# Reordering around the key and value projections: memory-output products, late query squares and the staging of the gate weights

A Trainium2 kernel in Tile, reviewed for correctness before it was run.

## The reference

~~~python
import jax, jax.numpy as jnp
from jax import lax
import numpy as np
D_MODEL = 1024
BATCH = 1
SEQ = 1024
DEPTH = 1
MEM_LEN = 256
HEAD_DIM = 64
NSA_HEADS = 8
NSA_GROUPS = 2
NSA_HPG = NSA_HEADS // NSA_GROUPS
NSA_WIDTH = NSA_HEADS * HEAD_DIM
KV_WIDTH = NSA_GROUPS * HEAD_DIM
CMP_BLOCK = 32
CMP_STRIDE = 16
CMP_HIDDEN = 256
SLC_BLOCK = 64
SLC_TOPK = 16
WINDOW = 512
NSA_Q_BLOCK = 64
FORCE = 1e6
CONV_WIDTH = 512
CONV_KSIZE = 31
MEM_HEADS = 4
MEM_HEAD_DIM = 128
MEM_WIDTH = MEM_HEADS * MEM_HEAD_DIM
N_BRANCH = 3
D_FF = -(-8 * D_MODEL // (3 * 256)) * 256
IN_COLS = NSA_WIDTH + 6 * KV_WIDTH + 3 * NSA_HEADS + 2 * CONV_WIDTH + MEM_WIDTH + N_BRANCH * D_MODEL
RMS_EPS = 1e-6
LN_EPS = 1e-5
kernel_name = "nsa_conformer_memxattn_gated_hybrid"
def rms_norm(x, g):
    xf = x.astype(jnp.float32)
    y = xf * lax.rsqrt(jnp.mean(xf * xf, axis=-1, keepdims=True) + RMS_EPS)
    return (y * g.astype(jnp.float32)).astype(x.dtype)
def layer_norm(x, g, b):
    xf = x.astype(jnp.float32)
    mu = jnp.mean(xf, axis=-1, keepdims=True)
    var = jnp.mean(jnp.square(xf - mu), axis=-1, keepdims=True)
    y = (xf - mu) * lax.rsqrt(var + LN_EPS) * g.astype(jnp.float32) + b.astype(jnp.float32)
    return y.astype(x.dtype)
def masked_softmax(s, mask):
    s = jnp.where(mask, s.astype(jnp.float32), -jnp.inf)
    m = jnp.max(s, axis=-1, keepdims=True)
    m = jnp.where(jnp.isfinite(m), m, 0.0)
    e = jnp.exp(s - m)
    den = jnp.sum(e, axis=-1, keepdims=True)
    return e / jnp.where(den > 0, den, 1.0)
def compress_blocks(kv, pos, w1, w2):
    b, g, s, dh = kv.shape
    chunks = kv.reshape(b, g, s // CMP_STRIDE, CMP_STRIDE, dh)
    blocks = jnp.concatenate([chunks[:, :, :-1], chunks[:, :, 1:]], axis=3)
    blocks = (blocks + pos).reshape(b, g, blocks.shape[2], CMP_BLOCK * dh)
    return jax.nn.gelu(blocks @ w1) @ w2
def nsa_attention(q, kc, vc, ks, vs, kw, vw, gate):
    b, g, hpg, s, dh = q.shape
    n_c = kc.shape[2]
    n_sel = ks.shape[2]
    topk = min(SLC_TOPK, n_sel)
    ratio = SLC_BLOCK // CMP_STRIDE
    scale = dh ** -0.5
    qb_len = NSA_Q_BLOCK
    cmp_end = jnp.arange(n_c) * CMP_STRIDE + CMP_BLOCK - 1
    sel_ids = jnp.arange(n_sel)
    bi = jnp.arange(b)[:, None, None, None]
    gi = jnp.arange(g)[None, :, None, None]
    def block(qb):
        q0 = qb * qb_len
        t = q0 + jnp.arange(qb_len)
        qq = lax.dynamic_slice_in_dim(q, q0, qb_len, axis=3) * scale
        gg = lax.dynamic_slice_in_dim(gate, q0, qb_len, axis=3)
        s_c = jnp.einsum('bghqd,bgcd->bghqc', qq, kc)
        p_c = masked_softmax(s_c, cmp_end[None, :] <= t[:, None])
        o_c = jnp.einsum('bghqc,bgcd->bghqd', p_c.astype(vc.dtype), vc)
        imp = jnp.sum(p_c, axis=2)
        imp = jnp.pad(imp, ((0, 0), (0, 0), (0, 0), (1, ratio * (n_sel + 1) - n_c - 1)))
        rows = imp.reshape(b, g, qb_len, n_sel + 1, ratio)
        imp_s = jnp.sum(rows[..., :-1, :], axis=-1) + rows[..., 1:, 0]
        cur = t // SLC_BLOCK
        forced = (sel_ids[None, :] == 0) | (sel_ids[None, :] == cur[:, None]) | (sel_ids[None, :] == cur[:, None] - 1)
        future = sel_ids[None, :] * SLC_BLOCK > t[:, None]
        imp_s = jnp.where(forced, FORCE, jnp.where(future, -FORCE, imp_s))
        _, idx = lax.top_k(imp_s, topk)
        k_g = ks[bi, gi, idx]
        v_g = vs[bi, gi, idx]
        tok = idx[..., None] * SLC_BLOCK + jnp.arange(SLC_BLOCK)
        s_s = jnp.einsum('bghqd,bgqkld->bghqkl', qq, k_g).reshape(b, g, hpg, qb_len, topk * SLC_BLOCK)
        m_s = (tok <= t[:, None, None]).reshape(b, g, 1, qb_len, topk * SLC_BLOCK)
        p_s = masked_softmax(s_s, m_s).reshape(b, g, hpg, qb_len, topk, SLC_BLOCK)
        o_s = jnp.einsum('bghqkl,bgqkld->bghqd', p_s.astype(v_g.dtype), v_g)
        kwb = lax.dynamic_slice_in_dim(kw, q0, WINDOW + qb_len, axis=2)
        vwb = lax.dynamic_slice_in_dim(vw, q0, WINDOW + qb_len, axis=2)
        pos = q0 - WINDOW + jnp.arange(WINDOW + qb_len)
        diff = t[:, None] - pos[None, :]
        m_w = (diff >= 0) & (diff < WINDOW) & (pos[None, :] >= 0)
        s_w = jnp.einsum('bghqd,bgkd->bghqk', qq, kwb)
        p_w = masked_softmax(s_w, m_w)
        o_w = jnp.einsum('bghqk,bgkd->bghqd', p_w.astype(vwb.dtype), vwb)
        return gg[..., 0:1] * o_c + gg[..., 1:2] * o_s + gg[..., 2:3] * o_w
    out = lax.map(block, jnp.arange(s // qb_len))
    out = jnp.transpose(out, (1, 0, 4, 2, 3, 5))
    return out.reshape(b, s, g * hpg * dh)
def hybrid_layer(x, mem, norm_mix, w_in, nsa_qk_norm, cmp_pos, cmp_w1, cmp_w2, w_nsa_out,
                 conv_w, conv_b, conv_ln_g, conv_ln_b, w_conv_out, norm_mem, w_mem_kv,
                 mem_qk_norm, w_mem_out, w_out, norm_ffn, w_gate, w_up, w_down):
    b, s, _ = x.shape
    xn = rms_norm(x, norm_mix)
    proj = xn @ w_in
    sizes = [NSA_WIDTH, 6 * KV_WIDTH, 3 * NSA_HEADS, 2 * CONV_WIDTH, MEM_WIDTH, N_BRANCH * D_MODEL]
    points = [int(p) for p in np.cumsum(sizes)[:-1]]
    q_nsa, kv_nsa, g_nsa, conv_in, q_mem, g_merge = jnp.split(proj, points, axis=-1)
    def heads(t_, n):
        return jnp.transpose(t_.reshape(b, s, n, HEAD_DIM), (0, 2, 1, 3))
    q = rms_norm(heads(q_nsa, NSA_HEADS), nsa_qk_norm[0]).reshape(b, NSA_GROUPS, NSA_HPG, s, HEAD_DIM)
    k_c, v_c, k_s, v_s, k_w, v_w = [heads(t_, NSA_GROUPS) for t_ in jnp.split(kv_nsa, 6, axis=-1)]
    kc = rms_norm(compress_blocks(k_c, cmp_pos[0], cmp_w1[0], cmp_w2[0]), nsa_qk_norm[1])
    vc = compress_blocks(v_c, cmp_pos[1], cmp_w1[1], cmp_w2[1])
    n_sel = s // SLC_BLOCK
    ks = rms_norm(k_s, nsa_qk_norm[2]).reshape(b, NSA_GROUPS, n_sel, SLC_BLOCK, HEAD_DIM)
    vs = v_s.reshape(b, NSA_GROUPS, n_sel, SLC_BLOCK, HEAD_DIM)
    pad = ((0, 0), (0, 0), (WINDOW, 0), (0, 0))
    kw = jnp.pad(rms_norm(k_w, nsa_qk_norm[3]), pad)
    vw = jnp.pad(v_w, pad)
    gate = jnp.transpose(jax.nn.sigmoid(g_nsa).reshape(b, s, NSA_GROUPS, NSA_HPG, 3), (0, 2, 3, 1, 4))
    o_nsa = nsa_attention(q, kc, vc, ks, vs, kw, vw, gate)
    br_nsa = o_nsa @ w_nsa_out
    a, ag = jnp.split(conv_in, 2, axis=-1)
    u = a * jax.nn.sigmoid(ag)
    u = jnp.pad(u, ((0, 0), (CONV_KSIZE - 1, 0), (0, 0)))
    u = lax.conv_general_dilated(u, conv_w, (1,), 'VALID', dimension_numbers=('NWC', 'WIO', 'NWC'),
                                 feature_group_count=CONV_WIDTH) + conv_b
    u = jax.nn.silu(layer_norm(u, conv_ln_g, conv_ln_b))
    br_conv = u @ w_conv_out
    qm = rms_norm(q_mem.reshape(b, s, MEM_HEADS, MEM_HEAD_DIM), mem_qk_norm[0])
    kvm = rms_norm(mem, norm_mem) @ w_mem_kv
    km, vm = jnp.split(kvm, 2, axis=-1)
    km = rms_norm(km.reshape(b, -1, MEM_HEADS, MEM_HEAD_DIM), mem_qk_norm[1])
    vm = vm.reshape(b, -1, MEM_HEADS, MEM_HEAD_DIM)
    s_m = jnp.einsum('bshd,bmhd->bhsm', qm, km).astype(jnp.float32) * (MEM_HEAD_DIM ** -0.5)
    p_m = jax.nn.softmax(s_m, axis=-1)
    o_m = jnp.einsum('bhsm,bmhd->bshd', p_m.astype(vm.dtype), vm).reshape(b, s, MEM_WIDTH)
    br_mem = o_m @ w_mem_out
    gm = jax.nn.sigmoid(g_merge).reshape(b, s, N_BRANCH, D_MODEL)
    merged = gm[:, :, 0] * br_nsa + gm[:, :, 1] * br_conv + gm[:, :, 2] * br_mem
    h = x + merged @ w_out
    hn = rms_norm(h, norm_ffn)
    return h + (jax.nn.silu(hn @ w_gate) * (hn @ w_up)) @ w_down
def setup_inputs(seed: int = 0) -> dict:
    key = jax.random.key(seed)
    k = jax.random.split(key, 24)
    f32 = jnp.float32
    L = DEPTH
    def nrm(kk, shape, fan_in):
        return jax.random.normal(kk, shape, f32) * (fan_in ** -0.5)
    def gain(kk, shape):
        return 1.0 + 0.02 * jax.random.normal(kk, shape, f32)
    def small(kk, shape):
        return 0.01 * jax.random.normal(kk, shape, f32)
    return {
        "x": jax.random.normal(k[0], (BATCH, SEQ, D_MODEL), f32),
        "mem": jax.random.normal(k[1], (BATCH, MEM_LEN, D_MODEL), f32),
        "norm_mix": gain(k[2], (L, D_MODEL)),
        "w_in": nrm(k[3], (L, D_MODEL, IN_COLS), D_MODEL),
        "nsa_qk_norm": gain(k[4], (L, 4, HEAD_DIM)),
        "cmp_pos": 2.0 * small(k[5], (L, 2, CMP_BLOCK, HEAD_DIM)),
        "cmp_w1": nrm(k[6], (L, 2, CMP_BLOCK * HEAD_DIM, CMP_HIDDEN), CMP_BLOCK * HEAD_DIM),
        "cmp_w2": nrm(k[7], (L, 2, CMP_HIDDEN, HEAD_DIM), CMP_HIDDEN),
        "w_nsa_out": nrm(k[8], (L, NSA_WIDTH, D_MODEL), NSA_WIDTH),
        "conv_w": nrm(k[9], (L, CONV_KSIZE, 1, CONV_WIDTH), CONV_KSIZE),
        "conv_b": small(k[10], (L, CONV_WIDTH)),
        "conv_ln_g": gain(k[11], (L, CONV_WIDTH)),
        "conv_ln_b": small(k[12], (L, CONV_WIDTH)),
        "w_conv_out": nrm(k[13], (L, CONV_WIDTH, D_MODEL), CONV_WIDTH),
        "norm_mem": gain(k[14], (L, D_MODEL)),
        "w_mem_kv": nrm(k[15], (L, D_MODEL, 2 * MEM_WIDTH), D_MODEL),
        "mem_qk_norm": gain(k[16], (L, 2, MEM_HEAD_DIM)),
        "w_mem_out": nrm(k[17], (L, MEM_WIDTH, D_MODEL), MEM_WIDTH),
        "w_out": nrm(k[18], (L, D_MODEL, D_MODEL), D_MODEL),
        "norm_ffn": gain(k[19], (L, D_MODEL)),
        "w_gate": nrm(k[20], (L, D_MODEL, D_FF), D_MODEL),
        "w_up": nrm(k[21], (L, D_MODEL, D_FF), D_MODEL),
        "w_down": nrm(k[22], (L, D_FF, D_MODEL), D_FF),
    }
def reference(x, mem, norm_mix, w_in, nsa_qk_norm, cmp_pos, cmp_w1, cmp_w2, w_nsa_out,
              conv_w, conv_b, conv_ln_g, conv_ln_b, w_conv_out, norm_mem, w_mem_kv,
              mem_qk_norm, w_mem_out, w_out, norm_ffn, w_gate, w_up, w_down):
    h = x
    for l in range(DEPTH):
        h = hybrid_layer(h, mem, norm_mix[l], w_in[l], nsa_qk_norm[l], cmp_pos[l], cmp_w1[l], cmp_w2[l],
                         w_nsa_out[l], conv_w[l], conv_b[l], conv_ln_g[l], conv_ln_b[l], w_conv_out[l],
                         norm_mem[l], w_mem_kv[l], mem_qk_norm[l], w_mem_out[l], w_out[l], norm_ffn[l],
                         w_gate[l], w_up[l], w_down[l])
    return h
_drawn_inputs = setup_inputs
def setup_inputs(seed=0):
    import zlib
    import numpy as np
    out = dict(_drawn_inputs(seed))
    spreads = {}
    factors = {'norm_mix': 6.408,
     'nsa_qk_norm': 8.0,
     'cmp_pos': 31.723,
     'conv_b': 39.999,
     'conv_ln_g': 32.906,
     'conv_ln_b': 182.206,
     'norm_mem': 8.0,
     'mem_qk_norm': 8.0,
     'norm_ffn': 14.336}
    for name, (base, spread) in spreads.items():
        noise = np.random.default_rng([zlib.crc32(name.encode()), seed]).standard_normal(out[name].shape)
        drawn = base * np.exp(spread * noise) if base else spread * noise
        out[name] = __import__('jax').numpy.asarray(drawn.astype(out[name].dtype))
    for name, factor in factors.items():
        out[name] = (out[name] * factor).astype(out[name].dtype)
    return out
~~~

## The kernel before

This version passed the check below.

Parts that the change does not touch are left out, as marked.

~~~python
from contextlib import ExitStack
import concourse.bass as bass
import concourse.tile as tile
from concourse import mybir
from concourse.masks import make_identity
from concourse._compat import with_exitstack
F32 = mybir.dt.float32
F32R = mybir.dt.float32r
BF16 = mybir.dt.bfloat16
AF = mybir.ActivationFunctionType
OP = mybir.AluOpType
AX = mybir.AxisListType
PSUM = bass.MemoryType.PSUM
DRAM = bass.MemoryType.DRAM
P = 128
S = 1024
D = 1024
NT = S // P
KT = D // P
FF = 2816
MEM = 256
NEG = -1.0e30
BIG = 3.0e38
RMS_EPS = 1e-6
LN_EPS = 1e-5
C_Q, C_KC, C_VC, C_KV, C_G, C_A, C_AG, C_QM, C_GM = 0, 512, 640, 768, 1280, 1304, 1816, 2328, 2840
TAPS = 31
FILL, TAP = 2000000, 1000000
ORDER = mybir.DependencyInfo(mybir.DependencyClass.NoSync, mybir.DependencyReason.DATA)
N_EARLY = 12
WB, SPREAD = 6, 84
TAP_LEAD = 12
N_MAIN, N_W, N_F = 16, 3, 2
# ... lines 34 to 38 left out
):
# ... lines 40 to 43 left out
    cp = ctx.enter_context(tc.tile_pool(name="consts", bufs=1))
    slabs = ctx.enter_context(tc.tile_pool(name="slabs", bufs=N_MAIN))
    wsp = ctx.enter_context(tc.tile_pool(name="wsp", bufs=N_W))
    wfp = ctx.enter_context(tc.tile_pool(name="wfp", bufs=N_F))
    stage = ctx.enter_context(tc.tile_pool(name="stage", bufs=2))
    t4p = ctx.enter_context(tc.tile_pool(name="t4p", bufs=4))
    t2p = ctx.enter_context(tc.tile_pool(name="t2p", bufs=6))
    fstp = ctx.enter_context(tc.tile_pool(name="fstp", bufs=1))
    fzp = ctx.enter_context(tc.tile_pool(name="fzp", bufs=2))
    smp = ctx.enter_context(tc.tile_pool(name="smp", bufs=12))
    cnt = [3, 2, 2]
    psp = [ctx.enter_context(tc.tile_pool(name=f"psp{i}", bufs=c, space=PSUM)) for i, c in enumerate(cnt)]
    pfp = ctx.enter_context(tc.tile_pool(name="pfp", bufs=8 - sum(cnt), space=PSUM))
    drp = ctx.enter_context(tc.tile_pool(name="drp", bufs=1, space=DRAM))
    count = [0]
    def nm(s):
        count[0] += 1
        return f"{s}_{count[0]}"
    def slab(shape, dt=F32R):
        return slabs.tile([P] + shape, dt, tag="slab", name=nm("slab"))
    def wslab(shape, dt=F32R):
        return wsp.tile([P] + shape, dt, tag="wsl", name=nm("wsl"))
    def fslab(shape, dt=F32R):
        return wfp.tile([P] + shape, dt, tag="fsl", name=nm("fsl"))
# ... lines 68 to 71 left out
    def t4(shape, dt=F32):
        return t4p.tile([P] + shape, dt, tag="t4", name=nm("t4"))
    def t2(shape, dt=F32, p=P):
        return t2p.tile([p] + shape, dt, tag="t2", name=nm("t2"))
    def small(n):
        if n > 8:
            return smp.tile([P, n], F32, tag="smw", name=nm("smw"), bufs=3)
        return smp.tile([P, n], F32, tag="sm", name=nm("sm"))
    order = [i for j in range(max(cnt)) for i, c in enumerate(cnt) if j < c]
    def bank(shape, dt=F32, p=P, at=None):
# ... lines 82 to 84 left out
        return psp[at].tile([p] + shape, dt, tag=f"ps{at}", name=nm("ps"))
    def fbank(shape, dt=F32, p=P):
        return pfp.tile([p] + shape, dt, tag="pf", name=nm("pf"))
# ... lines 88 to 91 left out
    def const(shape, dt, name, p=P):
        return cp.tile([p] + shape, dt, tag=name, name=name)
# ... lines 94 to 101 left out
    def sub(eng, o, a, b):
        eng.tensor_tensor(o, a, b, op=OP.subtract)
    def split(hi, lo, src, eng=None):
        m = nc.scalar.copy(hi, src)
        return m, (eng or nc.vector).tensor_tensor(lo, src, hi.bitcast(F32), op=OP.subtract)
# ... lines 107 to 113 left out
    products = []
    def mm(o, a, b, start, stop):
        m = nc.tensor.matmul(o, a, b, start=start, stop=stop)
        n = 1
# ... lines 118 to 161 left out
    pd = drp.tile([2, 4, 2, 4, 32, 4, P], F32, tag="pd", name="pd")
    zd = drp.tile([3, KT, P, S], F32, tag="zd", name="zd")
    ud = drp.tile([4, P, S], F32, tag="ud", name="ud")
    od = drp.tile([4, P, S], F32, tag="od", name="od")
    md = drp.tile([4, P, 2, S], F32, tag="md", name="md")
    qraw = drp.tile([2, NT, P, 512], F32, tag="qraw", name="qraw")
    qt_m = drp.tile([NT, 4, 32, 4, P], F32, tag="qt_m", name="qt_m")
    qt_n = drp.tile([NT, 2, 2, 32, 4, P], F32, tag="qt_n", name="qt_n")
    gcol = const([2 * KT], F32, "gcol")
    def follow(m, i, why):
        tc.add_manual_dep(m.ins, i.name, ORDER, reason=why)
# ... lines 173 to 180 left out
    def turn_pair(src, g0, dests, after=None):
        for kp in range(4):
# ... lines 183 to 187 left out
            for kk in range(2):
                los.append(nc.vector.scalar_tensor_tensor(lo[:, kk], b[:, kk], g[kk], hi[:, kk].bitcast(F32),
                                                          op0=OP.mult, op1=OP.subtract).ins)
    def turned_pair(js, kp, after=None, at=None):
        b = bank([2, 256], at=at)
        for kk in range(2):
            k = 2 * kp + kk
            for tt in range(2):
                m = nc.tensor.transpose(b[:, kk, tt * P:(tt + 1) * P], js[tt][:, k * P:(k + 1) * P], ident)
                if after is not None:
                    follow(m, after, "tiles by turns with products")
        return b
    XN = [[None] * 4 for _ in range(2)]
    def xn(hl, k, half, a=0, b=512):
        return XN[half][k // 2][:, hl, k % 2, a:b]
    def rows2(src, r0):
        xs = slab([2, D], F32)
# ... lines 205 to 210 left out
    def turn_x(tp):
        half, q = tp // 2, tp % 2
        if q == 0:
            for kp in range(4):
                XN[half][kp] = slab([2, 2, 512])
        turn_pair(xin[tp], 0, lambda kp: tuple(XN[half][kp][:, hl, :, q * 256:(q + 1) * 256] for hl in range(2)),
                  products[-12 if tp == 1 else -1][0] if tp else None)
    def unit(src, shape, alloc=wslab, eng=None, load=False, after=None):
        if alloc is fslab:
            st = fstp.tile([P] + shape, F32, tag="fst", name=nm("fst"))
        else:
            st = stage.tile([P] + shape, F32, tag="st", name=nm("st"))
        ld = nc.sync.dma_start(st, src)
        w = alloc([2] + shape)
        m, part = split(w[:, 0], w[:, 1], st, eng)
        lows.append(part.ins)
        if after is not None:
            follow(m, after, "weights' cast behind attention's")
        return (w, ld.ins) if load else w
# ... lines 230 to 235 left out
    def chan_proj(w, half, act=xn, n=P, alloc=bank):
        o = alloc([512])
        for k in range(KT):
            mm3(o[:n], w[:, 0, k, :], w[:, 1, k, :], act(0, k, half), act(1, k, half), k == 0, k == KT - 1)
        return o
    def tok_proj(ws, tp, act=xn, alloc=bank, between=None):
        o = alloc([2, 256])
        for tt in range(2):
            if tt == 1 and between is not None:
                between()
            t = 2 * tp + tt
            half, a = t // 4, (t % 4) * P
            for k in range(KT):
                w = ws[k // 4]
                mm3(o[:, tt, :], act(0, k, half, a, a + P), act(1, k, half, a, a + P), w[:, 0, k % 4, :],
                    w[:, 1, k % 4, :], k == 0, k == KT - 1)
        return o
    def wide_unit(w, c0, u, alloc=wslab, eng=None):
        st = stage.tile([P, 2, 512], F32, tag="st", name=nm("st"))
        nc.sync.dma_start(st, wide_rows(w, c0, u))
        if alloc is t4:
            w_ = (t4([2, 512], F32R), t4([2, 512], F32R))
        else:
            w_ = alloc([2, 2, 512])
            w_ = (w_[:, 0], w_[:, 1])
        split(w_[0], w_[1], st, eng)
        return w_
    def wide_rows(w, c0, u):
        return w[u * 256:(u + 1) * 256, c0:c0 + 512].rearrange("(k p) c -> p k c", p=P)
    def wide_proj(ws, t):
        o = bank([512])
        half, a = t // 4, (t % 4) * P
        if t == 0 and len(products) == 0:
            for k0 in (0, 4):
                for hx, hw in ((0, 0), (1, 0), (0, 1)):
                    for k in range(k0, k0 + 4):
                        mm(o, xn(hx, k, half, a, a + P), ws[k // 2][hw][:, k % 2, :], k + hx + hw == 0,
                           k == KT - 1 and hw == 1)
            return o
        for k in range(KT):
            hi, lo = ws[k // 2]
            mm3(o, xn(0, k, half, a, a + P), xn(1, k, half, a, a + P), hi[:, k % 2, :], lo[:, k % 2, :], k == 0, k == KT - 1)
        return o
    def queries(ws, t, j, stat):
        h = stat.shape[2]
        ps = wide_proj(ws, t)
        raw, sq = t2([512]), t2([h, 512 // h])
        m = nc.scalar.copy(raw, ps)
        if j == 0:
            follow(m, roots[-1], "behind the next rows' roots")
        nc.sync.dma_start(qraw[j, t], raw)
        nc.scalar.activation(sq, ps.rearrange("p (h d) -> p h d", h=h), AF.Square)
        nc.vector.tensor_reduce(stat[:, t, :], sq, axis=AX.X, op=OP.add)
    def stat_rms(stat, after=None):
        m = nc.scalar.activation(stat, stat, AF.Sqrt, scale=stat.shape[2] / 512.0, bias=RMS_EPS)
        if after is not None:
            follow(m, after, "roots behind the exponentials")
        nc.vector.reciprocal(stat, stat)
    def square_fetch(j, t, bufs):
        nc.sync.dma_start(bufs[0], qraw[j, t])
        return bufs
    def square_queries(j, t, stat, after=None, bufs=None):
        h = stat.shape[2]
        raw, sq = bufs or square_fetch(j, t, (t2([512]), t2([512])))
        v = raw.rearrange("p (h d) -> p h d", h=h)
        m = nc.gpsimd.tensor_tensor(v, v, stat[:, t, :, None].to_broadcast([P, h, 512 // h]), op=OP.mult)
        if after is not None:
            follow(m, after, "scaled behind the memory values' parts")
        if j == 0:
            nc.vector.transpose(sq.rearrange("p (c h s) -> p h c s", c=4, h=4),
                                raw.rearrange("p (h c s) -> p h c s", h=4, c=4))
            o = qt_m[t].rearrange("c r a x -> r c a x")
        else:
            for g in range(2):
                nc.vector.transpose(sq.rearrange("p (g c h s) -> p g h c s", g=2, c=2, h=4)[:, g],
                                    raw.rearrange("p (g h c s) -> p g h c s", g=2, h=4, c=2)[:, g])
            o = qt_n[t].rearrange("g c r a x -> r (g c) a x")
        for a in range(4):
            nc.sync.dma_start(o[:, :, a], sq[32 * a:32 * a + 32].rearrange("p (c x) -> p c x", c=4))
    def heads_norm(v, qn, highs=None, others=None):
        a, h, d = v.shape[1:]
        sq = t2([a, h, d])
        m = nc.scalar.activation(sq, v, AF.Square)
        if highs:
            highs()
        ss = small(a * h)
        nc.vector.tensor_reduce(ss, sq.rearrange("p a h d -> p (a h) d"), axis=AX.X, op=OP.add)
        if others:
            others()
        r = recip_rms(ss, d, RMS_EPS, a * h)
        rb = r.rearrange("p (a h) -> p a h", a=a)[:, :, :, None].to_broadcast([P, a, h, d])
        nc.vector.tensor_tensor(qn, v, rb, op=OP.mult)
        return m.ins
    def gain_mul(t, g):
        a, h, d = t.shape[1:]
        nc.vector.tensor_tensor(t, t, g[:, None, None, :].to_broadcast([P, a, h, d]), op=OP.mult)
    xin = [slab([2, D], F32)]
    for tt in range(2):
        nc.sync.dma_start(xin[0][:, tt, :], x[tt * P:(tt + 1) * P, :])
    rows = t2([P], p=2 * KT)
    nc.sync.dma_start(rows[:KT, :], norm_mix.rearrange("o (k p) -> (o k) p", p=P))
    nc.sync.dma_start(rows[KT:, :], norm_mem.rearrange("o (k p) -> (o k) p", p=P))
    b = bank([2 * KT])
    nc.tensor.transpose(b, rows, ident[:2 * KT, :2 * KT])
    nc.vector.tensor_copy(gcol, b)
    ws = [wide_unit(w_in, C_QM, u, alloc=slab, eng=e) for u, e in enumerate((nc.vector, nc.gpsimd))]
    raw_w = [t4([2, 512]) for _ in range(2)]
    for u in range(2):
        nc.sync.dma_start(raw_w[u], wide_rows(w_in, C_QM, 2 + u))
    xin += [rows2(x, tp * 256) for tp in range(1, 4)]
    nc.sync.dma_start(gm, mem_qk_norm.to_broadcast([P, 2, P]))
    nc.gpsimd.tensor_tensor(gm[:, 1, :], gm[:, 1, :], gm[:, 0, :], op=OP.mult)
    nc.gpsimd.tensor_scalar(gm[:, 1, :], gm[:, 1, :], float(P) ** -0.5, None, op0=OP.mult)
    rows_x(0)
    turn_x(0)
    for raw, eng in zip(raw_w, (nc.gpsimd, nc.vector)):
        w_ = slab([2, 2, 512])
        m = nc.vector.tensor_copy(w_[:, 0], raw)
        follow(m, los[3], "behind the first tiles' parts")
        part = eng.tensor_tensor(w_[:, 1], raw, w_[:, 0].bitcast(F32), op=OP.subtract)
        if eng is nc.vector:
            follow(part, los[7], "behind the first tiles' parts")
        ws.append((w_[:, 0], w_[:, 1]))
    rows_x(1)
# ... lines 360 to 365 left out
    stat_rms(rqm)
    nc.sync.dma_start(gn, nsa_qk_norm.to_broadcast([P, 4, 64]))
    nc.vector.tensor_tensor(gn[:, 1:4, :], gn[:, 1:4, :], gn[:, 0, None, :].to_broadcast([P, 3, 64]), op=OP.mult)
    rows = t2([512], p=TAPS + 3)
    nc.sync.dma_start(rows[0:TAPS, :], conv_w[0, :, 0, :])
# ... lines 371 to 373 left out
    b = bank([4, TAPS + 3])
    for ct in range(4):
        nc.tensor.transpose(b[:, ct, :], rows[:, ct * P:(ct + 1) * P], ident[:TAPS + 3, :TAPS + 3])
    nc.vector.tensor_copy(cw, b)
    prow = t2([2, P], p=16)
# ... lines 379 to 384 left out
    tw = drp.tile([4, 2, P, 2, 512], F32, tag="tw", name="tw")
    def out_rows(kh, dh, u):
        return wide_rows(w_out, dh * 512, 2 * kh + u)
    def weight_sums():
        for u in range(2):
            b11, b12, b22, b21 = (t4([2, 512]) for _ in range(4))
            for b_, kh, dh in ((b11, 0, 0), (b12, 0, 1), (b22, 1, 1), (b21, 1, 0)):
                follow(nc.sync.dma_start(b_, out_rows(kh, dh, u)), products[-1][0], "behind the queries' products")
            sub(nc.vector, b11, b12, b11)
            sub(nc.vector, b12, b22, b12)
# ... lines 395 to 398 left out
    U, taps, first_tap = [], [], None
    def tap(ct, s):
        u, acc = U[ct][:, 0], U[ct][:, 1]
        if s == 0:
            return nc.vector.tensor_scalar(acc, u, cw[:, ct, 30:31], cw[:, ct, 31:32], op0=OP.mult, op1=OP.add)
        return nc.vector.scalar_tensor_tensor(acc[:, s:], u[:, :S - s], cw[:, ct, 30 - s:31 - s], acc[:, s:],
                                              op0=OP.mult, op1=OP.add)
    for ct in range(4):
        wag = col_unit(w_in, C_AG + ct * P)
        wa = col_unit(w_in, C_A + ct * P)
        uc = slab([2, S], F32)
        U.append(uc)
        if ct == 0:
            weight_sums()
        for half in range(2):
            pg = chan_proj(wag, half)
            sg = t2([512])
            nc.scalar.activation(sg, pg, AF.Sigmoid)
            pa = chan_proj(wa, half)
            nc.vector.tensor_tensor(uc[:, 0, half * 512:(half + 1) * 512], pa, sg, op=OP.mult)
        taps += [(ct, s) for s in range(TAPS)]
        first_tap = first_tap or len(products)
        for t in (2 * ct, 2 * ct + 1):
            square_queries(0, t, rqm)
    st = stage.tile([P, KT, 24], F32, tag="st", name=nm("st"))
    nc.sync.dma_start(st, w_in[:, C_G:C_G + 24].rearrange("(k p) c -> p k c", p=P))
    wg = t2([KT, 64], F32R)
    nc.vector.memset(wg.bitcast(F32), 0.0)
    split(wg[:, :, 0:24], wg[:, :, 32:56], st)
    gT = t4([S])
    for half in range(2):
        c = slice(half * 512, (half + 1) * 512)
        ps = bank([512])
        for k in range(KT):
            for hl in range(2):
                mm(ps[:56], wg[:, k, 0:56], xn(hl, k, half), k == 0 and hl == 0, k == KT - 1 and hl == 1)
        nc.scalar.copy(gT[:24, c], ps[32:56])
        nc.vector.tensor_tensor(gT[:24, c], ps[:24], gT[:24, c], op=OP.add)
        nc.scalar.activation(gT[:24, c], gT[:24, c], AF.Sigmoid)
    b = bank([NT, 24])
    for t in range(NT):
        nc.tensor.transpose(b[:, t, :], gT[:24, t * P:(t + 1) * P], ident[:24, :24])
    nc.vector.tensor_copy(gsb, b)
    def compress_in(kind, c0):
        w = col_unit(w_in, c0)
        raw = t4([2, 512])
        for half in range(2):
            ps = chan_proj(w, half)
            for g in range(2):
                for par in range(2):
                    o = raw[par * 64:(par + 1) * 64, g, half * 256:(half + 1) * 256]
                    i = ps[g * 64:(g + 1) * 64, par::2]
                    nc.scalar.copy(o, i)
        rv = raw.rearrange("p g (i m) -> p m g i", m=8)
        AB = slab([2, 8, 2, 64], F32)
        A, B = AB[:, 0], AB[:, 1]
        nc.vector.tensor_tensor(A, rv, pos[:, kind, 0:8, None, None].to_broadcast([P, 8, 2, 64]), op=OP.add)
        nc.gpsimd.memset(B[:, :, :, 63:64], 0.0)
        for g in range(2):
            nc.vector.tensor_tensor(B[:, :, g, 0:63], rv[:, :, g, 1:64],
                                    pos[:, kind, 8:16, None].to_broadcast([P, 8, 63]), op=OP.add)
        return A, B
    def compress(kind, A, B):
        ph = [bank([P]) for _ in range(2)]
        for q in range(2):
# ... lines 464 to 466 left out
            for m in range(8):
                for j in range(2):
                    mm(ph[j], w1[:, m, j * P:(j + 1) * P], src[:, m], q == 0 and m == 0, q == 1 and m == 7)
        hT = t2([2, P])
        for j in range(2):
            nc.scalar.activation(hT[:, j, :], ph[j], AF.Gelu_apprx_tanh)
        return hT
    def compress_out(kind, hT, after=None):
        o = bank([64])
        for j in range(2):
            m = mm(o, hT[:, j, :], w2s[:, kind, j, :], j == 0, j == 1)
            if after is not None:
                follow(m, after, "second layer behind products")
        if kind == 0:
            jk, ss = t2([64]), small(1)
            nc.scalar.activation(jk, o, AF.Square, accum_out=ss)
            r = recip_rms(ss, 64, RMS_EPS, 1)
            kn = t2([64])
            nc.vector.scalar_tensor_tensor(kn, o, r, gn[:, 1, :], op0=OP.mult, op1=OP.mult)
            cat = t2([2, 64], F32R)
            split(cat[:, 0], cat[:, 1], kn)
            return cat
        vr = t2([2, 64], p=64)
        for g in range(2):
            nc.scalar.copy(vr[:, g, :], o[g * 64:(g + 1) * 64, :])
        split(vcmp[:64, :, 0:64], vcmp[:64, :, 64:128], vr)
        nc.scalar.copy(vcmp[64:], vcmp[:64].bitcast(F32))
    def turn_keys(cat, after):
        b = bank([P], F32R)
        follow(nc.tensor.transpose(b, cat.rearrange("p a d -> p (a d)"), identr), after, "turned behind products")
        nc.vector.tensor_copy(klast[:, :, 0:64], b.rearrange("p (g c) -> p g c", g=2).bitcast(F32))
    kin = compress_in(0, C_KC)
# ... lines 499 to 503 left out
    hv = compress(1, *vin)
    cat = compress_out(0, hk, products[-1][0])
    MN = [slab([2, 4, 256]) for _ in range(2)]
    turn_pair(xs, KT, lambda kp: tuple(MN[kp // 2][:, hl, 2 * (kp % 2):2 * (kp % 2) + 2, :] for hl in range(2)))
    def mn(hl, k, half, a, b):
        return MN[k // 4][:, hl, k % 4, a:b]
    KM = slab([2, 4, 256])
    VM = slab([2, 2, 512])
    for hp in range(2):
        ps = tok_proj(row_units(w_mem_kv, hp * 256), 0, mn).rearrange("p t (h d) -> p t h d", h=2)
        if hp == 0:
            turn_keys(cat, products[-1][0])
            compress_out(1, hv, products[-1][0])
        kn = t2([2, 2, P])
        heads_norm(ps, kn)
        gain_mul(kn, gm[:, 1, :])
        b = bank([2, 256])
        for h in range(2):
            for tt in range(2):
                nc.tensor.transpose(b[:, h, tt * P:(tt + 1) * P], kn[:, tt, h, :], ident)
        split(KM[:, 0, 2 * hp:2 * hp + 2, :], KM[:, 1, 2 * hp:2 * hp + 2, :], b)
    for hp in range(2):
        ps = tok_proj(row_units(w_mem_kv, 512 + hp * 256), 0, mn)
        split(VM[:, 0, :, hp * 256:(hp + 1) * 256], VM[:, 1, :, hp * 256:(hp + 1) * 256], ps)
    exps, stored = [], []
    def mem_qload(u):
        raw = t2([2, 4, 2, 32])
        for tt in range(2):
            nc.sync.dma_start(raw[:, tt], qt_m[2 * (u % 4) + tt, :, :, :, 64 * (u // 4):64 * (u // 4) + 64].rearrange(
                "c r a (h s) -> (c r) a h s", h=2))
        return raw
    def mem_queries(raw):
        QM = t4([2, 2, 2, 4, 32], F32R)
        for tt in range(2):
            m, _ = split(QM[:, 0, tt], QM[:, 1, tt], raw[:, tt].rearrange("p a h s -> p h a s"), nc.gpsimd)
            if exps:
                follow(m, exps[-1], "queries behind the exponentials")
        return QM
    def mem_softmax(hp, tp, QM):
# ... lines 543 to 558 left out
        for tt in range(2):
            for h in range(2):
                j = 2 * tt + h
                nc.scalar.activation(pm[:, tt, h, :], pm[:, tt, h, :], AF.Copy, scale=rec[:, j:j + 1])
        return pm
    def mem_squares(hp, tp, pm):
        T_ = t4([2, 4, 2, 2, 32])
        for tt in range(2):
            nc.vector.transpose(T_[:, :, :, :, tt, :].rearrange("p m c h s -> p h (m c) s"),
                                pm[:, tt].rearrange("p h (b s) -> p h b s", s=32))
        for a in range(4):
            stored.append(nc.sync.dma_start(pd[hp, tp, :, :, :, a, :].rearrange("m c r x -> r (m c) x"),
                                            T_[32 * a:32 * a + 32].rearrange("p m c h t s -> p (m c) (h t s)")).ins)
    def mem_load(hp, tp):
        PT = slab([2, 2, 4, 2, 2, 32])
        nc.sync.dma_start(PT[:, 1].bitcast(F32).rearrange("p m a h t s -> p m (a h t s)"),
                          pd[hp, tp].rearrange("m c r a x -> (c r) m (a x)"))
        return PT
    def mem_out(hp, tp, PT, after=None):
        follow(nc.scalar.copy(PT[:, 0], PT[:, 1].bitcast(F32)), after or exps[-1],
               "parts behind the next unit's exponentials")
        for mb in range(2):
            part = nc.gpsimd.tensor_tensor(PT[:, 1, mb], PT[:, 1, mb].bitcast(F32), PT[:, 0, mb].bitcast(F32),
                                           op=OP.subtract)
        o = bank([2, 256])
        for hl, h, mb in [(hl, h, mb) for hl in range(2) for h in range(2) for mb in range(2)]:
            hh = 2 * hp + h
            ov = o[:, h, :].rearrange("p (t a s) -> p t a s", t=2, a=4)
            p_ = PT[:, hl, mb, :, h].rearrange("p a t s -> p t a s")
            mm(ov, VM[:, 0, mb, hh * P:(hh + 1) * P], p_, (hl, h, mb) == (0, 0, 0), (hl, h, mb) == (1, 1, 1))
            if hl == 0:
                mm(ov, VM[:, 1, mb, hh * P:(hh + 1) * P], p_, False, False)
        om = [PT[:, hl, 0].rearrange("p a h t s -> p (a h t s)").rearrange("p (h t) -> p h t", h=2) for hl in range(2)]
        split(om[0], om[1], o)
        for hl in range(2):
            follow(nc.sync.dma_start(
                md[2 * hp:2 * hp + 2, :, hl, tp * 256:(tp + 1) * 256].rearrange("h p t -> p h t"),
                om[hl].bitcast(F32)), stored[-1], "outputs behind the squares")
        return part.ins
    def mem_attention(ws):
        raws, PT = [mem_qload(0), mem_qload(1)], {}
        QM = mem_queries(raws.pop(0))
        for u in range(8):
            if u < 6:
                raws.append(mem_qload(u + 2))
            pm = mem_softmax(u // 4, u % 4, QM)
            if u < 7:
                QM = mem_queries(raws.pop(0))
            mem_squares(u // 4, u % 4, pm)
            queries(ws, u, 1, rqn)
            if u > 1:
                part = mem_out(0 if u < 6 else 1, (u - 2) % 4, PT[u - 2])
            if u > 0:
                PT[u - 1] = mem_load((u - 1) // 4, (u - 1) % 4)
            if u == 3:
                stat_rms(rqn[:, 0:4])
            if u > 3:
                square_queries(1, u - 4, rqn, part)
        return [PT[6], mem_load(1, 3)]
    ws = [wide_unit(w_in, C_Q, u, alloc=slab if u == 3 else wslab) for u in range(4)]
    rest = mem_attention(ws)
    stat_rms(rqn[:, 4:8], exps[-1])
    KSW = [slab([2, S]) for _ in range(2)]
    nc.vector.tensor_copy(KSW[0][:, :, 0:64], klast[:, :, 0:64].bitcast(F32))
    def key_cols(s, t):
        if s == 1:
            return KSW[1][:, :, t * P:(t + 1) * P]
        return klast if t == NT - 1 else KSW[0][:, :, 64 + t * P:64 + (t + 1) * P]
    VSW = [slab([NT, 2, P]) for _ in range(2)]
    ws = [wide_unit(w_in, C_KV, u, alloc=t4 if u == 3 else wslab) for u in range(4)]
    def keys(t, cat):
        b = bank([2, 2, P], F32R)
        for j in range(4):
            nc.tensor.transpose(b[:, j // 2, j % 2, :], cat[:, j].rearrange("p a d -> p (a d)"), identr)
        for s in range(2):
            nc.vector.tensor_copy(key_cols(s, t), b[:, s].bitcast(F32))
    def fetch(t):
        r = t4([2, 512])
        return square_fetch(1, t, (r[:, 0], r[:, 1]))
    cats, fetched, kept = [], [fetch(4), fetch(5)], []
    for t in range(NT):
        if t < 4:
            square_queries(1, 4 + t, rqn, bufs=fetched.pop(0))
            if t < 2:
                fetched.append(fetch(6 + t))
        v = wide_proj(ws, t).rearrange("p (s a g d) -> p s a g d", s=2, a=2, g=2)
        if t in (1, 3):
            mem_out(1, 2 + t // 2, rest.pop(0), kept[t - 2] if t == 3 else None)
        kn = t2([2, 2, 64])
        vh, vl = ([VSW[s][:, t, :, 64 * l:64 * l + 64] for s in range(2)] for l in range(2))
        def highs():
            for s in range(2):
                nc.scalar.copy(vh[s], v[:, s, 1])
        def others():
            for s in range(2):
                sub(nc.vector, vl[s], v[:, s, 1], vh[s].bitcast(F32))
        kept.append(heads_norm(v[:, :, 0], kn, highs, others))
        nc.vector.tensor_tensor(kn, kn, gn[:, 2:4, None, :].to_broadcast([P, 2, 2, 64]), op=OP.mult)
        cat = t2([4, 2, 64], F32R)
        split(cat[:, :, 0, :], cat[:, :, 1, :], kn.rearrange("p s g d -> p (s g) d"))
        cats.append((t, cat))
        if t > 1:
            keys(*cats.pop(0))
    for c in cats:
        keys(*c)
    with low(TAP):
        along = products[first_tap:]
        total, run, j = sum(n for _, n in along), 0, 0
        for m, n in along:
            while j < len(taps) and run * (len(taps) + TAP_LEAD) >= j * total:
                tc.add_manual_dep(tap(*taps[j]).ins, m.name, ORDER, reason="taps along the projections")
                j += 1
            run += n
    for ct in range(4):
        nc.sync.dma_start(ud[ct], U[ct][:, 1])
    def balanced(n):
        return [n] if n <= 4 else [n - n // 2, n // 2]
    def softmax_tail(i, g, br, h0, rec, tiles):
        for h in range(2):
            c0 = (4 * g + h0 + h) * 3 + br
            nc.gpsimd.tensor_scalar(tiles[h], tiles[h], rec[:, h:h + 1], gsb[:, i, c0:c0 + 1], op0=OP.mult, op1=OP.mult)
    QS, OB, QN, PC, SPT, WT, WP, WF = {}, {}, {}, {}, {}, {}, {}, {}
    anchors, behind, tails, value_lows = [], [], [], []
    squares, mem_in, wcasts = [], [], []
    wd = drp.tile([2 * NT, 20, 32, 4, P], F32, tag="wd", name="wd")
# ... lines 684 to 704 left out
    def turn_q(i, g):
        QT = stage.tile([P, 2, 4, 4, 32], F32R, tag="st", name=nm("qt"))
        split(QT[:, 0], QT[:, 1], QN[(i, g)].rearrange("p a h s -> p h a s"), nc.gpsimd)
        QS[(i, g)] = QT.rearrange("p l h a s -> p l h (a s)")
    def scores(i, g, br, hp):
        if br == 1 and hp == 0:
            pc = t2([4, 64])
            PC[(i, g)] = [pc[:, h, :] for h in range(4)]
        QT = QS[(i, g)]
# ... lines 714 to 723 left out
        for h in range(2):
            hh = 2 * hp + h
            o, last = 0, None
            for ci, (K, c0, lead, n) in enumerate(parts):
                w = lead + n * P
                b = bank([512], at=0)[:, :w]
                mm(b, QT[:, 0, hh, :], K[:, g, c0:c0 + w], True, False)
                mm(b, QT[:, 1, hh, :], K[:, g, c0:c0 + w], False, True)
                if lead:
                    a_ = mn_[:, 6 + h:7 + h]
                    nc.vector.tensor_tensor_reduce(short[hh], b[:, :lead], cmask[:, i, :], op0=OP.add, op1=OP.min,
                                                   scale=-0.125, scalar=BIG, accum_out=a_)
                    nc.scalar.activation(short[hh], short[hh], AF.Exp, scale=-1.0, bias=a_,
                                         accum_out=den[:, 2 + h:3 + h])
                if ci == len(parts) - 1:
                    m = strip[:, 768 - n * P:]
                elif br == 2:
                    m = strip[:, :n * P]
                else:
                    m = strip[:, P:(n + 1) * P]
                acc = mn_[:, 3 * h + ci:3 * h + ci + 1]
                peak = nc.vector.tensor_tensor_reduce(
                    tiles[h][:, o:o + n * P], b[:, lead:], m, op0=OP.add, op1=OP.min, scale=-0.125,
                    scalar=BIG if last is None else last, accum_out=acc)
                last = acc
                o += n * P
            exps.append(nc.scalar.activation(tiles[h], tiles[h], AF.Exp, scale=-1.0, bias=last,
                                             accum_out=den[:, h:h + 1]).ins)
            if h == 0 and tails:
                tails.pop()(peak.ins)
        todo = list(behind)
        behind.clear()
        for f_ in todo:
            f_(peak.ins)
        def tail(after):
            n = 4 if br == 1 else 2
            follow(nc.vector.reciprocal(rec[:, :n], den[:, :n]), after, "reciprocals behind the next maxima")
            if br == 1:
                if i == 0:
                    nc.vector.tensor_scalar(rec[:, 2:4], rec[:, 2:4], rowok, None, op0=OP.mult)
                softmax_tail(i, g, 0, 2 * hp, rec[:, 2:4], short[2 * hp:2 * hp + 2])
            softmax_tail(i, g, br, 2 * hp, rec[:, 0:2], tiles)
# ... lines 766 to 843 left out
    def short_product(i, g):
        m = mm(OB[(i, g)].rearrange("p h q -> p (h q)"), vcmp[:, g, :], SPT[(i, g)].rearrange("p h q -> p (h q)"),
               True, False)
        anchors.append((3, m.ins))
    def values(u, tiles):
        i, g, br, hp = u
        o = OB[(i, g)]
# ... lines 851 to 911 left out
    with low(FILL):
# ... lines 913 to 915 left out
        for n_, h_ in halves:
# ... lines 917 to 922 left out
            for k in range(KT):
                first = mm3(ps, w[:, 0, k, :], w[:, 1, k, :], xn(0, k, h_), xn(1, k, h_), k == 0, k == KT - 1)
                if n_ >= N_EARLY:
                    at = min(j + 2, late - 1) if k == 0 else j
                    tc.add_manual_dep(first.ins, spread[at].name, ORDER, reason="spread over the attention")
                    j += 1
            z = fzp.tile([P, 512], F32, tag="fz", name=nm("fz"))
# ... lines 930 to 932 left out
    def layer_norm(units):
        U = [slab([2, S], F32) for _ in range(4)]
# ... lines 935 to 987 left out
    MG = [[None] * 4 for _ in range(2)]
# ... lines 989 to 1029 left out
    hd = drp.tile([4, P, 2, D], F32, tag="hd", name="hd")
    FH = FF // P // 2
    ad = drp.tile([FF // P, P, S], F32, tag="ad", name="ad")
    ads = drp.tile([4, FH, P, 512], F32, tag="ads", name="ads")
# ... lines 1034 to 1052 left out
    T = [[None] * 2 for _ in range(4)]
    raw, held, last = [None, None], [[], []], []
    def sb_fz():
        return fzp.tile([P, 2, 256], F32, tag="fz", name=nm("fz"))
# ... lines 1057 to 1068 left out
    def norm_h(tp, at=(None, None)):
# ... lines 1070 to 1074 left out
        rows_at = []
        def turned(kp):
            b = turned_pair(js[tp], kp, at=at[kp % 2])
            rows_at.append(split(XN[half][kp][:, 0, :, c], XN[half][kp][:, 1, :, c], b))
            return b
        def keep(n, j, v, c=c):
# ... lines 1081 to 1083 left out
            if last:
                for pair_ in last:
                    for m, behind in zip(two, pair_):
                        tc.add_manual_dep(m.ins, behind.ins.name, ORDER, reason="sums' parts behind the rows'")
# ... lines 1088 to 1121 left out
    gff = fstp.tile([P, D], F32, tag="fst", name="gff")
    nc.sync.dma_start(gff, norm_ffn.to_broadcast([P, D]))
    sq2 = [small(2) for _ in range(NT)]
    H = [slab([2, D], F32) for _ in range(4)]
# ... lines 1126 to 1153 left out
    es = drp.tile([2, P, 2, 4, P], F32, tag="es", name="es")
# ... lines 1155 to 1169 left out
    X = [bank([512], at=0) for _ in range(3)] + [fbank([512])]
    Y = [bank([512], at=1 + j // 2) for j in range(4)]
# ... lines 1172 to 1244 left out
    def pieces(f):
        st = []
        for w in (w_gate, w_up):
            r = stage.tile([P, 2, 4, P], F32, tag="st", name=nm("st"))
# ... lines 1249 to 1253 left out
        if f % 2 == 0:
            A, S12, S34 = (wslab([2, 2, 4, P]) for _ in range(3))
            U = fstp.tile([P, 2, 4, P], F32R, tag="fst", name=nm("u2"))
            U = (U[:, 0], U[:, 1])
        else:
            A, S12, S34 = (al([2, 2, 4, P]) for al in (fslab, fslab, slab))
            U = tuple(fzp.tile([P, 4, P], F32R, tag="fz", name=nm("u2")) for _ in range(2))
# ... lines 1261 to 1313 left out
    X, Y = [[fbank([512]) if i is None else bank([512], at=i) for i in at] for at in pools]
    H = [slab([2, D], F32) for _ in range(4)]
    def ch(k):
        return chain[k // 2][:, k % 2]
    def src2():
# ... lines 1319 to 1321 left out
        return stage.tile([P, 2, 512], F32, tag="st", name=nm("st"))
# ... lines 1323 to 1405 left out
_INS = ["x", "mem", "norm_mix", "w_in", "nsa_qk_norm", "cmp_pos", "cmp_w1", "cmp_w2", "w_nsa_out", "conv_w", "conv_b",
        "conv_ln_g", "conv_ln_b", "w_conv_out", "norm_mem", "w_mem_kv", "mem_qk_norm", "w_mem_out", "w_out",
        "norm_ffn", "w_gate", "w_up", "w_down"]
_OUTS = [((1, 1024, 1024), "float32")]
def kernel(**inputs):
# ... lines 1411 to 1417 left out
    for name in _INS:
        a = _np.ascontiguousarray(inputs[name])
        arrays[f"in_{name}_dram"] = a
        args.append(nc.dram_tensor(f"in_{name}_dram", a.shape, _mybir.dt.from_np(a.dtype), kind="ExternalInput").ap())
    for i, (shape, dtype) in enumerate(_OUTS):
        dt = _mybir.dt.from_np(_np.dtype(dtype))
        args.append(nc.dram_tensor(f"out_{i}_dram", shape, dt, kind="ExternalOutput").ap())
# ... lines 1425 to 1429 left out
~~~

## The change

The change reorders work so that the tensor and vector engines wait less. The gate weights are fetched and split during the last convolution channel, ahead of that channel's query squares. In the key/value loop the query squares move behind each tile's key normalisation, and an ordering edge keeps their transposes out of the keys' critical path. The last memory-attention output moves from tile 3 to tile 4, and its first product is ordered behind that tile's projection, so the tensor engine does not wait on its operands.

~~~diff
--- before.py
+++ after.py
@@ -293,9 +293,9 @@
         nc.vector.reciprocal(stat, stat)
     def square_fetch(j, t, bufs):
         nc.sync.dma_start(bufs[0], qraw[j, t])
         return bufs
-    def square_queries(j, t, stat, after=None, bufs=None):
+    def square_queries(j, t, stat, after=None, bufs=None, turned=None):
         h = stat.shape[2]
         raw, sq = bufs or square_fetch(j, t, (t2([512]), t2([512])))
         v = raw.rearrange("p (h d) -> p h d", h=h)
         m = nc.gpsimd.tensor_tensor(v, v, stat[:, t, :, None].to_broadcast([P, h, 512 // h]), op=OP.mult)
@@ -306,10 +306,12 @@
                                 raw.rearrange("p (h c s) -> p h c s", h=4, c=4))
             o = qt_m[t].rearrange("c r a x -> r c a x")
         else:
             for g in range(2):
-                nc.vector.transpose(sq.rearrange("p (g c h s) -> p g h c s", g=2, c=2, h=4)[:, g],
-                                    raw.rearrange("p (g h c s) -> p g h c s", g=2, h=4, c=2)[:, g])
+                m = nc.vector.transpose(sq.rearrange("p (g c h s) -> p g h c s", g=2, c=2, h=4)[:, g],
+                                        raw.rearrange("p (g h c s) -> p g h c s", g=2, h=4, c=2)[:, g])
+                if turned is not None:
+                    follow(m, turned, "turned behind the keys' products")
             o = qt_n[t].rearrange("g c r a x -> r (g c) a x")
         for a in range(4):
             nc.sync.dma_start(o[:, :, a], sq[32 * a:32 * a + 32].rearrange("p (c x) -> p c x", c=4))
     def heads_norm(v, qn, highs=None, others=None):
@@ -417,15 +419,16 @@
             pa = chan_proj(wa, half)
             nc.vector.tensor_tensor(uc[:, 0, half * 512:(half + 1) * 512], pa, sg, op=OP.mult)
         taps += [(ct, s) for s in range(TAPS)]
         first_tap = first_tap or len(products)
+        if ct == 3:
+            st = stage.tile([P, KT, 24], F32, tag="st", name=nm("st"))
+            nc.sync.dma_start(st, w_in[:, C_G:C_G + 24].rearrange("(k p) c -> p k c", p=P))
+            wg = t2([KT, 64], F32R)
+            nc.vector.memset(wg.bitcast(F32), 0.0)
+            split(wg[:, :, 0:24], wg[:, :, 32:56], st)
         for t in (2 * ct, 2 * ct + 1):
             square_queries(0, t, rqm)
-    st = stage.tile([P, KT, 24], F32, tag="st", name=nm("st"))
-    nc.sync.dma_start(st, w_in[:, C_G:C_G + 24].rearrange("(k p) c -> p k c", p=P))
-    wg = t2([KT, 64], F32R)
-    nc.vector.memset(wg.bitcast(F32), 0.0)
-    split(wg[:, :, 0:24], wg[:, :, 32:56], st)
     gT = t4([S])
     for half in range(2):
         c = slice(half * 512, (half + 1) * 512)
         ps = bank([512])
@@ -573,9 +576,9 @@
         PT = slab([2, 2, 4, 2, 2, 32])
         nc.sync.dma_start(PT[:, 1].bitcast(F32).rearrange("p m a h t s -> p m (a h t s)"),
                           pd[hp, tp].rearrange("m c r a x -> (c r) m (a x)"))
         return PT
-    def mem_out(hp, tp, PT, after=None):
+    def mem_out(hp, tp, PT, after=None, products_after=None):
         follow(nc.scalar.copy(PT[:, 0], PT[:, 1].bitcast(F32)), after or exps[-1],
                "parts behind the next unit's exponentials")
         for mb in range(2):
             part = nc.gpsimd.tensor_tensor(PT[:, 1, mb], PT[:, 1, mb].bitcast(F32), PT[:, 0, mb].bitcast(F32),
@@ -584,9 +587,11 @@
         for hl, h, mb in [(hl, h, mb) for hl in range(2) for h in range(2) for mb in range(2)]:
             hh = 2 * hp + h
             ov = o[:, h, :].rearrange("p (t a s) -> p t a s", t=2, a=4)
             p_ = PT[:, hl, mb, :, h].rearrange("p a t s -> p t a s")
-            mm(ov, VM[:, 0, mb, hh * P:(hh + 1) * P], p_, (hl, h, mb) == (0, 0, 0), (hl, h, mb) == (1, 1, 1))
+            m = mm(ov, VM[:, 0, mb, hh * P:(hh + 1) * P], p_, (hl, h, mb) == (0, 0, 0), (hl, h, mb) == (1, 1, 1))
+            if products_after is not None and (hl, h, mb) == (0, 0, 0):
+                follow(m, products_after, "values behind a later tile's products")
             if hl == 0:
                 mm(ov, VM[:, 1, mb, hh * P:(hh + 1) * P], p_, False, False)
         om = [PT[:, hl, 0].rearrange("p a h t s -> p (a h t s)").rearrange("p (h t) -> p h t", h=2) for hl in range(2)]
         split(om[0], om[1], o)
@@ -636,15 +641,13 @@
         r = t4([2, 512])
         return square_fetch(1, t, (r[:, 0], r[:, 1]))
     cats, fetched, kept = [], [fetch(4), fetch(5)], []
     for t in range(NT):
-        if t < 4:
-            square_queries(1, 4 + t, rqn, bufs=fetched.pop(0))
-            if t < 2:
-                fetched.append(fetch(6 + t))
         v = wide_proj(ws, t).rearrange("p (s a g d) -> p s a g d", s=2, a=2, g=2)
-        if t in (1, 3):
-            mem_out(1, 2 + t // 2, rest.pop(0), kept[t - 2] if t == 3 else None)
+        if t == 1:
+            mem_out(1, 2, rest.pop(0))
+        elif t == 4:
+            mem_out(1, 3, rest.pop(0), kept[1], products[-1][0])
         kn = t2([2, 2, 64])
         vh, vl = ([VSW[s][:, t, :, 64 * l:64 * l + 64] for s in range(2)] for l in range(2))
         def highs():
             for s in range(2):
@@ -652,12 +655,16 @@
         def others():
             for s in range(2):
                 sub(nc.vector, vl[s], v[:, s, 1], vh[s].bitcast(F32))
         kept.append(heads_norm(v[:, :, 0], kn, highs, others))
-        nc.vector.tensor_tensor(kn, kn, gn[:, 2:4, None, :].to_broadcast([P, 2, 2, 64]), op=OP.mult)
+        normed = nc.vector.tensor_tensor(kn, kn, gn[:, 2:4, None, :].to_broadcast([P, 2, 2, 64]), op=OP.mult)
         cat = t2([4, 2, 64], F32R)
         split(cat[:, :, 0, :], cat[:, :, 1, :], kn.rearrange("p s g d -> p (s g) d"))
         cats.append((t, cat))
+        if t < 4:
+            square_queries(1, 4 + t, rqn, bufs=fetched.pop(0), turned=normed.ins)
+            if t < 2:
+                fetched.append(fetch(6 + t))
         if t > 1:
             keys(*cats.pop(0))
     for c in cats:
         keys(*c)
~~~

## The check

The check is the build for the chip, then a run in the instruction-level simulator with its race detector on. The run must end, and the outputs must be finite and agree with the reference within bounds. The ways it can end:

A. it passes
B. a data race: two accesses to the same memory (SBUF, PSUM or DRAM) that nothing orders, a PSUM bank conflict among them
C. a semaphore race: a wait that different increments can meet, or an increment or clear that is not ordered with a wait and can change what the wait sees
D. deadlock or hang: instructions wait on each other for ever, whether the build finds the cycle, the simulator stops, or the run times out
E. NaN or inf turns up in an output or on the way
F. wrong values: finite, but they differ from the reference by more than the check allows
G. a read of memory that was never written or still holds another tile's data, or an access out of bounds
H. the build refuses the kernel: no space, an operand or instruction that the hardware rules do not allow, or a check of the builder such as low-precision accumulation
I. the chip stops the program with an error

## The review, before the run

The arithmetic is unchanged. The risks are slots, ordering edges and one PSUM accumulation group.

**New ordering edges.** `follow` adds NoSync edges, so a cycle would stop the build.
- `follow(m, turned, ...)` puts the transposes for tile 4+t behind `normed` of tile t. Both run on the vector engine, and `normed` is emitted first. It depends on `wide_proj(ws, t)`, and nothing there reads the fetched query buffers.
- `follow(m, products_after, ...)` puts a matmul behind the last product of tile 4, already emitted on the same engine.
- `kept[1]` is the instruction the old `kept[t - 2]` named at t = 3.
- No edge replaces a data dependency: each pair touches different tiles.

**t4 tag, 4 slots.** The first writes are the two halves of `ws[3]`, then r4, r5, r6, r7. `ws[3]` holds two slots until tile 7. r6 needs r4 released, which waits on `normed` of tile 0. r7 needs r5 released, which waits on tile 1. `fetched` pops 4, 5, 6, 7 in order.

**t2 tag, 6 slots.** `wg` now precedes raw and sq of queries 6 and 7, so five slots cover them. `wg` is released by the gate products, which need no later t2 tile. In the key loop at most three `cat` tiles, `sq` and `kn` live together, as before.

**Slab tag, 16 slots.** This is the tightest count, because PT for unit 7 and `VM` now live until tile 4.
- XN (8), `VM`, two PT tiles, two KSW and two VSW make 15, which leaves one slot for the four `U` tiles.
- Taps are released at `run * 136 >= j * total`. U[0] to U[2] end at j = 92, about 68% of the products. The key loop starts at roughly 80%.
- Those taps and their `ud` stores therefore depend on nothing in the key loop. Only U[3] may remain, so the total is exactly 16.
- VSW and KSW never have to wait for the moved `mem_out`, so tile 4's products cannot be waiting on their own successors.

**PSUM banks.** The rotation now runs v3, k1, v4, o, k2 instead of v3, o, k1, v4, k2. The number of banks is the same, so the rotation after the loop keeps its phase. v0 to v4 drain through `heads_norm` independently of the moved output.

**Accumulation in `mem_out`, the least trusted place.** Only product (0,0,0) has start set and only it carries the new edge, while h = 1 writes other columns of the same bank. Were an h = 1 product to run first, it would add onto stale bits, and the later start would clear its bits and lose its sum. Tile's dependency tracker keeps any same-bank pair within a tensor in order, two matmuls by queue order only, so h = 1 stays behind the start. Without that this would give wrong values on a chip.

**Gate weights.** `st` keeps its place in the stage order, because `square_queries` takes no stage tile. `memset` covers all 64 columns before the split, so `wg[:, k, 0:56]` reads only written data. The `ct == 3` branch runs once, before the gate loop.

**Data into and out of the squares.** `qraw[1, t]` is stored long before the fetch. `qt_n` is written later than before, but its readers still follow in the code and the DRAM tile is tracked. `rqn[:, 4:8]` is finished before the loop.

**Returned handles.** `mm` already returns an instruction in `compress_out`. `tensor_tensor` results are used with `.ins` elsewhere. `nc.vector.transpose` is now used this way in `square_queries`, a small risk.

**Numerics.** Operands, product order within each accumulation and dtypes are the same.

A: 87%
B: 2%
C: 1%
D: 5%
E: 0.5%
F: 2%
G: 1%
H: 1%
I: 0.5%

Forecast: A

## The result

The version passed the check. It also gave the right result on a Trainium2 chip.

## Which parts matter

Each of these was run through the same check:

- the change without its part at lines 640 to 646 (from `if t < 4:`) of the kernel before: was refused by the build ("IndexError: pop from empty list /   line 1435, in kernel: hybrid_layer_kernel(tc, *args) /   line 646, in hybrid_layer_kernel: square_queries(1, 4 + t, rqn, bufs=fetched.pop(0))")

## Why

**The fetch list and the moved squares.** `fetched` starts as tiles 4 and 5. Trip 0 pops tile 4 and appends tile 6, and trip 1 pops tile 5 and appends tile 7. Trips 2 and 3 pop tiles 6 and 7, so there are four fetches and four pops.

The run with a part left out shows what happens when the old block stays in place beside the new one. Each of the first trips then pops twice. Six fetches are used up by the end of trip 2, and the first pop of trip 3 finds an empty list: "IndexError: pop from empty list". That run decides the bookkeeping only. It is refused while the kernel is being traced, so it tests no ordering.

**The t4 slots.** By their allocations, `ws[3]` holds two of the four t4 slots and the fetches of tiles 4 and 5 hold the other two. The fetch of tile 6 comes later in the code than the squares of tile 4, and it waits for their buffers. Those squares carry the new edge `follow(m, turned, "turned behind the keys' products")`.

`turned` is `normed.ins` of the same trip, which is already emitted and reads no fetched query. The chain therefore runs backwards in code order and closes no cycle. An edge to an instruction that itself needed a later fetch would close one (not run).

**The reused name `m`.** In `square_queries` the edge for `after` is attached before the transposes assign `m` again. If the order were reversed, that edge would land on a transpose (not run).

**The moved `mem_out`.** `products[-1][0]` is read after `wide_proj(ws, t)` at t == 4, so it names an earlier product on the same engine. `kept[1]` is what `kept[t - 2]` named at t == 3.

No new slab tile is first written between the old place and the new one. `VSW` is first written in trip 0. `KSW[1]` is first written by the first `keys` call, in trip 2. The unit's longer life thus adds nothing to the peak in the order of the code. A trip number outside `range(NT)` would leave its part of `md` unwritten (not run).

**The accumulation bank.** Only product (0,0,0) has start set, and only it received the edge. By the PSUM page of the Trainium skill, a starting matmul clears the written-bits of its whole bank on the quadrants it writes. The sum of an h = 1 product issued earlier would therefore be overwritten by the next h = 1 product behind the start. Tile keeps accesses to one bank of one tensor in order, so the products behind the start stay behind it. The old version used the same flags.

**The gate weights.** `memset` comes before `split(wg[:, :, 0:24], wg[:, :, 32:56], st)`, so the columns that `wg[:, k, 0:56]` reads are written. In the reverse order the weights would become zero (not run). `wg` and the two pairs of `raw` and `sq` need five of the six t2 slots.

**Not settled.** The part left out also covers lines 645 and 646, so that run put the old calls of `mem_out` back, without the `products_after` edge, but it was refused before any ordering was tested. No run that got past the tracing leaves out the `turned` edge, the `products_after` edge or the gate move. The evidence does not show whether each is needed, or whether the kernel became faster. The rotation inside `bank` and the weights in `mm` are in left-out lines.

## On a chip

The result states that this version also gave the right values on a Trainium2 chip, so correctness there does not rest on the simulator alone. One such run says nothing of timing. By the PSUM page of the Trainium skill, written-bits stay set until the next starting matmul that covers that bank and quadrant, so `mem_out` relies on its starting product on every run.

## The review in hindsight

The forecast was right. The deciding step was to ask of every new edge whether its target is already emitted and independent of what it holds back: "nothing there reads the fetched query buffers", and for the matmul edge "already emitted on the same engine". The count "`fetched` pops 4, 5, 6, 7 in order" is the bookkeeping that the run with a part left out breaks.

One argument was weaker than it needed to be. The slab count rests on "The key loop starts at roughly 80%", a figure whose product weights lie in left-out lines. A shorter proof was in the loop itself: no slab tile is first written between the old and new places of the last `mem_out`, so in the order of the code its longer life cannot raise a demand that the passing version already met.

Product (0,0,0) was a sensible place to trust least, and the review named the rule that keeps the other products behind it.

## What to carry to other kernels

When a block that consumes a list moves inside a loop, count appends and pops over every trip. A leftover copy of the old block emptied the list here and the build refused the kernel. For each added ordering edge, check that its target is already emitted and depends on nothing the edge delays. When an edge falls on a matmul with start set, check what keeps the other products of that bank behind it, because the start clears the bits of the whole bank on its quadrants.
